# A change to a kernel

A Trainium2 kernel in raw Bass. Each change is traced through the code before it is run; then its result is given, and at the end why.

## The inputs

From the reference program:

~~~python
D_MODEL = 1024
BATCH = 1
SEQ = 256
DEPTH = 2
EPS = 1e-6
D_FF = -(-8 * D_MODEL // (3 * 256)) * 256
POOL_WINDOWS = (2, 4, 8, 16)
POOL_WIDTH = D_MODEL // 2
POOL_GROUP = POOL_WIDTH // len(POOL_WINDOWS)
HGRN_HEADS = 4
HGRN_DK = 128
HGRN_DV = (D_MODEL // 2) // HGRN_HEADS
HGRN_CHUNK = 64
HGRN_KW = HGRN_HEADS * HGRN_DK
HGRN_VW = HGRN_HEADS * HGRN_DV
HYB_IN = POOL_WIDTH + 2 * HGRN_KW + 2 * HGRN_VW
HYB_OUT = POOL_WIDTH + HGRN_VW
DIL_GROUPS = ((128, 1), (512, 4), (2048, 16))
ATT_HEADS_PER_GROUP = 8
ATT_HEAD_DIM = 64
ATT_GROUP_WIDTH = ATT_HEADS_PER_GROUP * ATT_HEAD_DIM
N_ATT_HEADS = len(DIL_GROUPS) * ATT_HEADS_PER_GROUP
ATT_QKV = 3 * len(DIL_GROUPS) * ATT_GROUP_WIDTH
ATT_OUT = ATT_GROUP_WIDTH
REL_BUCKETS = 32
REL_MAX_DIST = 2048
N_HYB = (DEPTH + 1) // 2
N_ATT = DEPTH // 2
D_MIX = D_MODEL
FOX_HEADS = 8
FOX_HEAD_DIM = 64
FOX_WIDTH = FOX_HEADS * FOX_HEAD_DIM
Q_BLOCK = 128
S5_WIDTH = D_MIX - FOX_WIDTH
S5_GROUP = 16
S5_STATE = 64
def setup_inputs(seed=0):
    out = dict(first_inputs(seed))
    for name, value in second_inputs(seed + 1).items():
        if name != "x":
            out[name + "_2"] = value
    return out
def setup_inputs(seed=0):
    import zlib
    import numpy as np
    out = dict(_drawn_inputs(seed))
    spreads = {}
    factors = {'s5_a_re_2': 64.0,
     's5_a_im_2': 33.464,
     's5_log_dt_2': 41.136,
     's5_b_re_2': 40.496,
     's5_b_im_2': 38.424,
     's5_c_re_2': 51.176,
     's5_c_im_2': 43.112,
     's5_b_glu_2': 52.529,
     'mlstm_conv_b_2': 27.375,
     'mlstm_i_bias_2': 36.987,
     'moe_b_group_2': 22.079,
     'moe_b_expert_2': 26.955}
    for name, (base, spread) in spreads.items():
        noise = np.random.default_rng([zlib.crc32(name.encode()), seed]).standard_normal(out[name].shape)
        drawn = base * np.exp(spread * noise) if base else spread * noise
        out[name] = jnp.asarray(drawn.astype(out[name].dtype))
    for name, factor in factors.items():
        out[name] = (out[name] * factor).astype(out[name].dtype)
    return out
~~~

## The kernel

This version passes the check below. Parts that the changes do not touch are left out, as marked.

~~~python
import math
from contextlib import ExitStack
import numpy as np
import concourse.bass as bass
from concourse import mybir
ALU = mybir.AluOpType
ACTF = mybir.ActivationFunctionType
F32 = mybir.dt.float32
F32R = mybir.dt.float32r
I32 = mybir.dt.int32
AX = mybir.AxisListType
P = 128
S = 256
# ... lines 14 to 18 left out
LOOK = 3
NFAR = 7
NJOB = 5
NTURN = 4 * NJOB
ARENA = 16128
# ... lines 24 to 37 left out
    out, at = {}, 0
# ... lines 39 to 52 left out
        for at, count in ranges:
# ... lines 54 to 109 left out
PLAN, FIRST = weight_plan()
# ... lines 111 to 116 left out
STAGES = list(FIRST)
# ... lines 118 to 122 left out
    at = 1
# ... lines 124 to 139 left out
        at = last + (4 if p < 5 else 5)
# ... lines 141 to 148 left out
    piece.update((x, 22) for x in ADA_BEHIND_LEVELS)
    place, count, before, load = [], [], [], {}
# ... lines 151 to 177 left out
    place, count, before = [], [], []
    last, times, near, far = {}, {}, 0, 0
    for n, (_, kind, _, _, _) in enumerate(PLAN):
# ... lines 181 to 195 left out
        self.sem, self.n = sem, 0
# ... lines 197 to 206 left out
        sem, n = u.free
# ... lines 208 to 210 left out
    def wait(self, at=None):
        sem, n = at or self.last
        self.e.wait_ge(sem, n)
class Use:
    def __init__(self, b, fill, free, before, piece):
        self.b, self.fill, self.free, self.before, self.piece = b, fill, free, before, piece
class Ring:
    def __init__(self, base, fill, free):
        self.base, self.fill, self.free = base, fill, free
        size = len(fill)
        self.i, self.filled, self.freed, self.prior, self.uses = 0, [0] * size, [0] * size, [None] * size, {}
# ... lines 222 to 225 left out
        before = []
# ... lines 227 to 240 left out
        self.uses[tag] = u
        return u
def v3(ap, n):
    return ap.rearrange("p (a b) -> p a b", a=n)
# ... lines 245 to 252 left out
        self.t, self.at, self.end = t, at, end
    def take(self, n):
        at = self.at
# ... lines 256 to 258 left out
def build(nc, a, out):
    ctx = ExitStack()
    with ctx:
# ... lines 262 to 273 left out
        XT = sb("XT", 2048)
# ... lines 275 to 281 left out
        AD = sb("AD", 2048)
        T1R = rounded("T1R", 2048)
        T1 = sb("T1", 2048)
        T2R = rounded("T2R", 2048)
        T2 = sb("T2", 2048)
# ... lines 287 to 290 left out
        ARR = rounded("ARR", ARENA)
        AR = sb("AR", ARENA)
        MC = sb("MC", 168)
# ... lines 294 to 299 left out
        s_glu, s_out, s_gate, s_lnrow = (sig(f"s_{n}_landed") for n in ("glu", "out", "gaterow", "lnrow"))
# ... lines 301 to 305 left out
        s_sq, s_t2, s_xl, s_diag, s_mu = (sig(f"s_{n}_made") for n in ("sq", "t2", "xl", "diag", "mu"))
        s_xn, s_v, s_y, s_upd, s_fin = (sig(f"s_{n}_made") for n in ("xn", "v", "y", "upd", "fin"))
        s_gh, s_gl = sig("s_gh_made"), sig("s_gl_made")
        ring = Ring(0, [sig(f"s_bank{i}_filled").sem for i in range(4)], [sig(f"s_bank{i}_free").sem for i in range(4)])
# ... lines 310 to 313 left out
        def par(name, a0=0, n=None, p=P):
            at, w = PO[name]
            n = w - a0 if n is None else n
            return PR[0:p, at + a0:at + a0 + n]
        def cst(name, a0=0, n=None, p=P):
            at, w = CO[name]
            n = w - a0 if n is None else n
            return CT[0:p, at + a0:at + a0 + n]
        ident, onesd = cst("ident"), cst("onesd")
        xh, xl = v3(XH[:, :], 8), v3(XL[:, :], 8)
        gh, gl = v3(GH[:, :], 8), v3(GL[:, :], 8)
        t2 = v3(T2[:, :], 8)
        junk, diag = T2[:, :], v3(T2[:, 1792:2048], 2)
        post_row = (T1[:, 1536:2048], T2[:, 1536:2048])
        ln_g, ln_b = AD[:, 0:1024], AD[:, 1024:2048]
        csil, csil_d = SM[:, 8:16], SM[:, 0:8]
        st_post, st_pre, st_ln = (MC[:, 96 + 24 * i:120 + 24 * i] for i in range(3))
        def bank(b, lo=0, hi=512, p=P, p0=0):
            t = PSA if b < 4 else PSB
            o = (b % 4) * 512
            return t[p0:p0 + p, o + lo:o + hi]
        def quarter(t, b):
            return t[:, 512 * b:512 * b + 512]
# ... lines 337 to 347 left out
        ends = sorted(list(FIRST.values())[1:] + [len(PLAN)])
        def used(n):
            stage = sum(1 for x in ends if x <= n)
            if n + 1 in ends:
                return s_y.sem, 4 * (stage + 1)
            return s_used.sem, n + 1 - stage
        GLB, at = {}, 0
# ... lines 355 to 358 left out
        STAGE = {n: i for i, n in enumerate(FIRST)}
# ... lines 360 to 371 left out
        ada_at += [AR[:, x:x + 1024] for x in range(2048, 15360, 1024)] + [T1[:, 0:1024]]
# ... lines 373 to 385 left out
        aSb = [T1[:, 0:768], T1[:, 768:1536], T2[:, 0:768]]
        aot = T1[:, 768:1792]
        r = Region(AR, 0, ARENA)
        YS, fqf, fuf = (v3(r.take(1024), 4) for _ in range(3))
# ... lines 390 to 393 left out
        fSb, fpts = [r.take(256) for _ in range(3)], [r.take(256) for _ in range(2)]
        sC, sS = ([v3(r.take(1024), 4) for _ in range(4)] for _ in range(2))
        s5c = [r.take(16) for _ in range(13)]
# ... lines 397 to 401 left out
        Br, Bi, sGr, sGi = (v3(x, 4) for x in (T1[:, 0:1024], T1[:, 1024:2048], T2[:, 0:1024], T2[:, 1024:2048]))
# ... lines 403 to 405 left out
        mqk = [v3(r.take(2048), 8) for _ in range(2)]
        mvt, mog = v3(r.take(2048), 2), v3(r.take(2048), 8)
        mpad, macc = [r.take(260) for _ in range(4)], [r.take(256) for _ in range(4)]
        mlf, mg, mmr, mwk = (r.take(256)[0:8, :] for _ in range(4))
        mSb, mDb = [r.take(256) for _ in range(3)], [r.take(256) for _ in range(2)]
        mpts = [r.take(256) for _ in range(2)]
        mnm, mem = SM[:, 500:532], SM[:, 532:564]
# ... lines 413 to 419 stand in the diff
        r = Region(AR, r.at, 15376)
# ... lines 421 to 426 stand in the diff
            sm_at[0] += n
            return SM[:, sm_at[0] - n:sm_at[0]]
        rl = v3(SM[:, 600:640], 2)
        r_m1, r_g4, r_ex, r_sm, r_ow, r_gv = (small(2), v3(small(8), 2), v3(small(8), 2), small(2), v3(small(16), 2),
                                              small(2))
# ... lines 432 to 437 left out
        r_c, r_zero, r_end, r_base, r_le = (small(4) for _ in range(5))
        r_qq, r_q, r_a, r_tf = v3(small(8), 2), small(2), small(1), small(NJOB)
        etab = [small(8) for _ in range(2)]
        eshare_at = sm_at[0]
        eshare = v4(small(32), 2, 4)
        ecount = [eshare[:, 0, 0, :]] + [small(4) for _ in range(NJOB - 2)] + [eshare[:, 1, 3, :]]
        r_tile, r_job = small(NJOB).bitcast(I32), small(NJOB).bitcast(I32)
# ... lines 445 to 461 left out
        s_eol = sig("s_eout_low_made")
        s_ta, s_lg, s_upa = (sig(f"s_{n}_made") for n in ("first_t2", "logits", "first_upd"))
        s_oh, s_gam, s_pick, s_xhj, s_xlj = (sig(f"s_{n}_made") for n in ("onehot", "groups", "pick", "xhj", "xlj"))
        s_sil, s_acc, s_eout, s_xp = (sig(f"s_{n}_made") for n in ("sil", "acc", "eout", "xp"))
        s_mix, s_share, s_ecount = (sig(f"s_{n}_made") for n in ("mix", "share", "ecount"))
        def psb_free(stage):
            if stage == 0:
                return []
            return [(s_xn.sem, 4 * stage)] if stage <= 4 else [(s_v.sem, 4 * (stage - 4))]
        block = ctx.enter_context(nc.Block())
        @block.tensor
        def _(e):
            taken = [0]
            def mm(o, l, r, start, stop, skip=False):
                return e.matmul(o, l, r, start=start, stop=stop, skip_group_check=skip)
# ... lines 477 to 480 left out
            def use(tag, k=1, of=ring, fill=None, free=None):
                u = of.take(tag, taken[0] - 1, k, fill, free)
                for sem, n in u.before:
                    e.wait_ge(sem, n)
                return u
            def busy(count):
                prior = ring.prior[ring.i]
                if prior:
                    e.wait_ge(*prior)
                for _ in range(count):
                    mm(bank(ring.base + ring.i, 0, 256), ident, cst("hm", 0, 256), True, True)
# ... lines 492 to 552 left out
            def down(i, made, first, last):
                n, h, l = piece()
                e.wait_ge(s_gl.sem, made)
                for b in range(4):
                    ts, fs = slice(b // 2 * P, b // 2 * P + P), slice(b % 2 * 512, b % 2 * 512 + 512)
                    t = mm3(bank(4 + b), gh[:, i, ts], gl[:, i, ts], h[:, fs], l[:, fs], first, last)
                    if last:
                        t.then_inc(s_y.sem, 1)
                if not last:
                    t.then_inc(s_used.sem, 1)
            def down_by_tiles(rows, made, last):
                ps = []
                for m in range(2):
                    ts = slice(m * P, m * P + P)
                    for x, i in enumerate(rows):
                        end = last and x == len(rows) - 1
                        if m == 0:
                            ps.append(piece())
                            e.wait_ge(s_gl.sem, made[x])
                        n, h, l = ps[x]
                        for half in range(2):
                            fs = slice(half * 512, half * 512 + 512)
                            t = mm3(bank(4 + 2 * m + half), gh[:, i, ts], gl[:, i, ts], h[:, fs], l[:, fs], False, end)
                            if end:
                                t.then_inc(s_y.sem, 1)
                        if m and not end:
                            t.then_inc(s_used.sem, 1)
            def into_features(stage, src, by, ready, each=1):
                st = STAGE[stage]
                for j in range(8):
                    o = j % each * 256
                    if o == 0:
                        u = use(("tp", st, j), free=(s_t2.sem, 8 * st + j + each))
                    if j % 4 == 0:
                        e.wait_ge(*ready[j // 4])
                    for m in range(2):
                        to, part = bank(u.b, o + m * P, o + m * P + P), src[:, m * 1024 + j * P:m * 1024 + j * P + P]
                        t = e.transpose(to, part, ident) if by is None else mm(to, part, by[m], True, True)
                    if j % each == each - 1:
                        t.then_inc(u.fill[0], 1)
            def pre(n):
                if n:
                    busy(17)
                into_features(STAGES[n], XT, (diag[:, 0, :], diag[:, 1, :]), [(s_diag.sem, 2 * n + 2)] * 2, 1 if n else 2)
            def wait_sums_read(stage):
# ... lines 598 to 612 stand in the diff
                            at = m * 1024 + (j + x) * P
# ... lines 614 to 627 stand in the diff
                u = use(("pt", i), 1 if n <= 4 else 2, of=pring)
                e.wait_ge(*made)
                for x in range(n):
                    t = e.transpose(bank(u.b + x // 4, (x % 4) * P, (x % 4) * P + P), src[:, x * P:(x + 1) * P], ident)
                t.then_inc(u.fill[0], 1)
            def turn_out(stage, src, tiles):
                us = [use((stage, "tf", f), free=(s_gl.sem, GLB[stage] + f // 2 + 1)) for f in range(0, 4, 2)]
                for m in range(2):
                    e.wait_ge(s_ot.sem, tiles + m + 1)
                    for f in range(4):
                        u = us[f // 2]
                        t = e.transpose(bank(u.b, f % 2 * 256 + m * P, f % 2 * 256 + m * P + P),
                                        src[:, m * 512 + f * P:m * 512 + (f + 1) * P], ident)
# ... lines 641 to 644 left out
            busy(14)
            shifts = use(("ada", 1), of=pring)
            e.wait_ge(s_csil.sem, 1)
            for x in ADA_BY_PE:
# ... lines 649 to 653 left out
                for f in range(8):
                    mm(bank(shifts.b, f, f + 1), ada_at[ADA_PLACE[x]][:, f * P:(f + 1) * P], csil[:, x - 8:x - 7],
                       x == ADA_BY_PE[0] and f == 0, False, skip=True)
            e.wait_ge(s_adastep.sem, ada_count(15))
            for f in range(8):
                t = mm(bank(shifts.b, f, f + 1), accs[1][:, f * P:(f + 1) * P], onesd[:, 0:1], False, f == 7, skip=True)
# ... lines 660 to 668 left out
            for s in range(2):
                u = use(("pp", s))
# ... lines 671 to 724 left out
            u = use("rb", 2, free=(s_yh.sem, 1))
# ... lines 726 to 734 left out
            def gated(stage, n, aside):
                for i in range(n + 1):
# ... lines 737 to 741 left out
                    if i:
                        if i == 1:
                            aside(-1)
                            wait_sums_read(STAGE[stage])
# ... lines 746 to 791 left out
            wait_sums_read(STAGE["att"])
# ... lines 793 to 821 left out
            into_features("fox", XT, None, [(s_xn.sem, 15), (s_xn.sem, 16)])
            u = use("fgate")
            e.wait_ge(s_foxg.sem, 16)
            for k in range(8):
                e.wait_ge(s_t2.sem, 8 * STAGE["fox"] + k + 1)
# ... lines 827 to 863 left out
            wait_sums_read(STAGE["fox"])
            e.wait_ge(s_rows.sem, 4)
            def fox_scores(i):
# ... lines 867 to 870 left out
                u = use(("fs", i), free=(s_exp.sem, 16 + i + 1))
                mm(bank(u.b, n - P, n), ident, cst("causal"), True, False, skip=True)
                t = mm(bank(u.b, 0, n), fq_at[h % 2][:, h // 2, qt * P:qt * P + P], fk_at[h % 2][:, h // 2, 0:n],
                       False, True, skip=True)
# ... lines 875 to 930 left out
            def gather(l, tile):
                u = use((("moe", l), "in", tile), 2, free=(s_xlj.sem, 4 * l + 2 * tile + 2))
# ... lines 933 to 939 left out
            def places(l, tile):
                u = use((("moe", l), "places", tile), 2)
                e.wait_ge(s_rd.sem, l + 1)
                for m in range(2):
                    e.transpose(bank(u.b, m * P, m * P + P), epick[tile][:, m * P:m * P + P], ident)
# ... lines 945 to 947 left out
            def moe(l):
                stage = ("moe", l)
                def gate_and_up(u, i, part):
# ... lines 951 to 953 left out
                    if j in (0, NJOB - 1):
                        tile = j // (NJOB - 1)
# ... lines 956 to 958 left out
                    else:
                        jh, jl = emix[(j - 1) % 2]
                        if i % 4 == part == 0:
                            e.wait_ge(s_mix.sem, 2 * (NJOB - 2) * l + 2 * j)
# ... lines 963 to 966 left out
                def turn_product(i):
                    u = use((stage, "turned", i), free=(s_gl.sem, GLB[stage] + i + 1))
                    e.wait_ge(*ring.uses[stage, "gu", i].free)
                    for x in range(2):
                        t = e.transpose(bank(u.b, x * P, x * P + P), etmp[i % 2][:, x * P:x * P + P], ident)
                    t.then_inc(u.fill[0], 1)
                def expert_down(i):
                    j, x = divmod(i, 4)
                    if x == 0:
                        wait_sums_read(STAGE[stage])
                        if j >= 2:
                            e.wait_ge(s_eol.sem, 2 * NJOB * l + 2 * j - 2)
                    for kk in range(2):
# ... lines 980 to 982 left out
                        for half in range(2):
                            fs = slice(512 * half, 512 * half + 512)
                            t = mm3(bank(4 + 2 * (j % 2) + half), gh[:, g, 0:P], gl[:, g, 0:P], h[:, fs], lo[:, fs],
                                    x == kk == 0, x == 3 and kk == 1)
                            if x == 3 and kk == 1 and (half == 0 or i == NTURN - 1):
# ... lines 988 to 1001 stand in the diff
                busy(6)
                for i in range(NTURN + 1):
                    j, x = divmod(i, 4)
                    if i < NTURN:
                        u = use((stage, "gu", i), fill=used(taken[0] + 3))
# ... lines 1007 to 1013 left out
                    if i == 0:
                        places(l, 0)
                    if i == 1:
                        gather(l, 1)
# ... lines 1018 to 1033 stand in the diff
                o = 64 * (k // 4) + 8 * (k % 4)
                return mlsg[:, o:o + 40]
            u = use("mgate", free=(s_mg.sem, 2))
            e.wait_ge(s_mlsg.sem, 64)
            for k in range(8):
                e.wait_ge(s_t2.sem, 8 * STAGE["mls"] + k + 1)
                t = mm(bank(u.b, 0, 256, p=40), mls_gates(k), t2[:, k, :], k == 0, k == 7)
# ... lines 1041 to 1048 left out
            def mls_scores(i):
                h, qt = divmod(i, 2)
                n = (qt + 1) * P
                if i % 4 == 0:
                    if i:
                        busy(4)
                    e.wait_ge(s_silu.sem, i + 4)
                u = use(("ms", i))
                mm(bank(u.b, 0, n), mqk[0][:, h, qt * P:qt * P + P], mqk[1][:, h, 0:n], True, True)
                mm(bank(u.b, 256 + n - P, 256 + n), ident, cst("causal"), True, False, skip=True)
                t = mm(bank(u.b, 256, 256 + n), row_of(h, 8), mg[:, 0:n], False, True, skip=True)
# ... lines 1060 to 1075 left out
            u = use("mgt")
# ... lines 1077 to 1081 left out
            wait_sums_read(STAGE["mls"])
# ... lines 1083 to 1104 left out
        def _(e):
            A = Own(e, s_act)
            high, known = [0], [0]
            def act(o, i, f, bias=0.0, scale=1.0, accum=None):
                if accum is None:
                    return e.activation(o, i, f, bias=bias, scale=scale)
                return e.activation(o, i, f, bias=bias, scale=scale, accum_out=accum)
            def hi_to(n):
                while high[0] <= min(n, KNOWN[known[0]]):
                    m = high[0]
                    high[0] += 1
                    e.wait_ge(s_raw[RAW_PLACE[m]].sem, 16 * RAW_COUNT[m])
                    if m >= NSPLIT:
                        sem, k = used(m - NSPLIT)
                        e.wait_ge(sem, k)
                    A(e.copy(hi_slot(m), raw_slot(m)), s_hi)
            def filled(u):
                if u.piece >= 0:
                    hi_to(u.piece + LOOK)
                e.wait_ge(*u.fill)
            def stage_done(stage, j):
                hi_to(ends[STAGE[stage]] - 1 + LOOK)
                e.wait_ge(s_y.sem, 4 * STAGE[stage] + j + 1)
            def square(out, src, sum_, bias=0.0):
                A(act(out, src, ACTF.Square, bias=bias, scale=1.0 / 32.0, accum=sum_), s_sq)
            def keep_features(st, j, scale, bias):
                each = 1 if st else 2
                u = ring.uses["tp", st, j - j % each]
                filled(u)
                A(act(t2[:, j, :], bank(u.b, j % each * 256, j % each * 256 + 256), ACTF.Identity, bias=bias, scale=scale),
                  s_t2)
            def pre(n):
                for b in range(4):
                    if n:
                        e.wait_ge(s_xn.sem, 4 * (n - 1) + b + 1)
                    square(quarter(junk, b), quarter(XT, b), st_pre[:, b:b + 1])
                shift, sc = MC[:, n * 24:n * 24 + 8], MC[:, n * 24 + 8:n * 24 + 16]
                if n == 0:
                    hi_to(0)
                e.wait_ge(*(ring if n else pring).uses["ada", ADA_PARTS.index((n, 0))].free)
                for j in range(8):
                    if n == 0 and j == 4:
                        hi_to(1)
                    keep_features(n, j, sc[:, j:j + 1], shift[:, j:j + 1])
            def post(n, stage):
                for b in range(4):
                    stage_done(stage, b)
# ... lines 1152 to 1185 stand in the diff
                if i % 16 >= 2:
                    e.wait_ge(s_val.sem, val)
                o = (u.b - 4) * 512
                e.copy(dst[:, 0:n * P], PSB[:, o:o + n * P]).then_inc(u.free[0], 1)
            def high_out(stage):
# ... lines 1191 to 1195 left out
            A(act(csil, par("c"), ACTF.Silu), s_csil)
            e.wait_ge(s_e0.sem, 1)
            A(act(h_e0, h_e0, ACTF.Exp), s_ahyb)
            e.wait_ge(s_x.sem, 32)
            pre(0)
            for s in range(2):
                u = ring.uses["q", s]
                filled(u)
                A.frees(act(Qh[:, s * 512:(s + 1) * 512], bank(u.b), ACTF.Silu), u)
            for s in range(2):
                u = ring.uses["f", s]
                filled(u)
                act(Fh[:, s * 512:(s + 1) * 512], bank(u.b), ACTF.Sigmoid)
                A.frees(act(Kh[:, s * 512:(s + 1) * 512], bank(u.b), ACTF.Sigmoid, scale=-1.0), u)
            for s in range(2):
                u = ring.uses["pp", s]
                filled(u)
                act(YP[:, 2 * s, :], bank(u.b, 0, 256), ACTF.Copy, scale=par("pscale", 2 * s, 1))
                A.frees(act(YP[:, 2 * s + 1, :], bank(u.b, 256, 512), ACTF.Copy, scale=par("pscale", 2 * s + 1, 1)), u)
# ... lines 1215 to 1221 left out
            for s in range(2):
                u = ring.uses["g", s]
                filled(u)
                A.frees(act(Sg[:, s * 512:(s + 1) * 512], bank(u.b), ACTF.Silu), u)
# ... lines 1226 to 1396 left out
            def moe(l):
# ... lines 1398 to 1420 left out
                def keep_sums(j):
                    n = FIRST[stage] + 24 * j + (27 if j < NJOB - 1 else 23)
                    hi_to(n + LOOK)
                    for half in range(2):
                        if half and j < NJOB - 1:
                            e.wait_ge(*used(n))
                        else:
                            e.wait_ge(s_acc.sem, (NJOB + 1) * l + j + half + 1)
                        A(e.copy(quarter(eouts[j][0], half), bank(4 + 2 * (j % 2) + half)), s_eout)
                for m in range(2):
                    if m:
                        e.wait_ge(s_upd.sem, 2 * l + 1)
                    else:
                        e.wait_ge(s_upa.sem, 2 * l + 1)
                    tile = slice(m * 1024, m * 1024 + 1024)
                    A(e.copy(v3(T1[:, tile], 8), XT[:, tile].rearrange("p (q k) -> p k q", k=8)), s_xp)
                known[0] = l + 1
                hi_to(FIRST[stage])
                e.wait_ge(s_rx.sem, 2 * l + 1)
                A(act(r_ex, r_g4, ACTF.Exp), s_ra)
                hi_to(FIRST[stage] + 2)
                gathered(0)
                e.wait_ge(s_rx.sem, 2 * l + 2)
                A(act(r_p2, r_p2, ACTF.Exp), s_ra)
                for i in range(NTURN + 1):
# ... lines 1446 to 1451 left out
                    if i < NTURN:
                        u = ring.uses[stage, "gu", i]
                        filled(u)
                        A(act(etmp[i % 2], bank(u.b, 0, 256), ACTF.Silu), s_sil)
# ... lines 1456 to 1462 left out
                    if i == 3:
                        shared(1)
                    if x == 1 and 0 < j < NJOB - 2:
                        mixed(j + 1)
                        shared(j + 1)
# ... lines 1468 to 1474 stand in the diff
                for x in range(2):
                    c = 4 * p + 2 * kind + x
                    if c >= 4:
                        e.wait_ge(s_conv.sem, c - 3)
                    A(e.copy(mpad[c % 4][:, 3:259], bank(u.b, x * 256, x * 256 + 256)), s_pad)
            def silus(p):
                for c in range(4 * p, 4 * p + 4):
                    if c < 4:
                        hi_to(FIRST["mls"] + 6 + c)
                    e.wait_ge(s_conv.sem, c + 1)
                    A(act(mqk[c % 4 // 2][:, 2 * p + c % 2, :], macc[c % 4], ACTF.Silu), s_silu)
            def open_gates(p):
                u = ring.uses["mo", p]
                filled(u)
                A.frees(act(mog[:, 2 * p:2 * p + 2, :], v3(bank(u.b), 2), ACTF.Sigmoid), u)
            hi_to(FIRST["mls"] + 4)
# ... lines 1491 to 1494 left out
            hi_to(ring.uses["mqk", 0, 1].piece + LOOK)
# ... lines 1496 to 1498 left out
            hi_to(u.piece + LOOK)
            e.wait_ge(*u.free)
            A(act(mem, mnm, ACTF.Exp), s_em)
            for i in range(17):
                if i < 16:
# ... lines 1504 to 1509 left out
                    A(act(mDb[i % 2][:, 0:n], bank(u.b, 256, 256 + n), ACTF.Exp,
# ... lines 1511 to 1516 left out
                    silus(i // 4 + 1)
                    open_gates(i // 4 + 1)
            for x in range(2):
                hi_to(ends[STAGE["mls"]] - 8 - 1 + LOOK)
                e.wait_ge(s_mh.sem, 2 * x + 2)
# ... lines 1522 to 1528 stand in the diff
            low, known = [0], [0]
            meanwhile, later = [], []
            def ts(o, i, s1, s2, op0, op1=None):
                if op1 is None:
                    return e.tensor_scalar(o, i, s1, None, op0)
                return e.tensor_scalar(o, i, s1, s2, op0, op1)
            def stt(o, i, s, j, op0, op1):
                return e.scalar_tensor_tensor(out=o, in0=i, scalar=s, in1=j, op0=op0, op1=op1)
# ... lines 1537 to 1542 left out
            def lo_to(n):
                while low[0] <= min(n, KNOWN[known[0]]):
                    m = low[0]
                    low[0] += 1
                    e.wait_ge(s_hi.sem, m + 1)
                    V(tt(lo_slot(m), raw_slot(m), hi_slot(m).bitcast(F32), ALU.subtract), s_lo)
                    for x in ADA_STEP.get(m, ()):
                        ada_step(x)
                    if m in ADA_END:
                        ada_end(ADA_END[m])
                    for g in meanwhile:
                        next(g, None)
            def filled(u):
                if u.piece >= 0:
                    lo_to(u.piece + LOOK)
                e.wait_ge(*u.fill)
            def stage_done(stage, j):
                lo_to(ends[STAGE[stage]] - 2 + LOOK)
                e.wait_ge(s_y.sem, 4 * STAGE[stage] + j + 1)
            def ada_step(x):
# ... lines 1563 to 1568 left out
                else:
                    e.wait_ge(s_adastep.sem, ada_count(x) - 1)
                    V(stt(acc, w, csil_d[:, k:k + 1], acc, ALU.mult, ALU.add), s_adastep)
# ... lines 1572 to 1589 left out
            def rsqrt(v, y, t, sig=None):
                c = math.sqrt(0.375)
                V.wait()
                V(ts(y.bitcast(I32), v.bitcast(I32), -0.5, RSQRT_SEED, ALU.mult, ALU.add))
                V.wait()
                V(tt(t, y, y, ALU.mult))
                V.wait()
                V(stt(t, t, c, v, ALU.mult, ALU.mult))
                V.wait()
                V(stt(t, t, -1.25 / c, t, ALU.add, ALU.mult))
                V.wait()
                V(stt(y, t, 1.875, y, ALU.add, ALU.mult))
                V.wait()
                V(tt(t, y, y, ALU.mult))
                V.wait()
                V(stt(t, t, -0.5, v, ALU.mult, ALU.mult))
                V.wait()
                V(stt(y, t, 1.5, y, ALU.add, ALU.mult), sig)
            def rms(st, made):
                v, y, t = st[:, 12:14], st[:, 14:16], st[:, 16:18]
                s = v3(st[:, 0:4], 2)
                e.wait_ge(s_sq.sem, made)
# ... lines 1612 to 1614 left out
            def diagonals(y):
                V.wait()
                for m in range(2):
                    V(ts(diag[:, m, :], ident, y[:, m:m + 1], None, ALU.mult), s_diag)
            def split_features(st):
                at = [None] * 8
                for j in range(8 + 1):
                    if j < 8:
                        e.wait_ge(s_t2.sem, 8 * st + j + 1)
                        at[j] = V(e.tensor_copy(xh[:, j, :], t2[:, j, :]))
                    i = j - 1
                    if i >= 0:
                        V.wait(at[i])
                        V(tt(xl[:, i, :], t2[:, i, :], xh[:, i, :].bitcast(F32), ALU.subtract), s_xl)
            def pre(n):
                diagonals(rms(st_pre, 8 * n + 4))
                if n:
                    lo_to(ends[n - 1] - 1 + LOOK)
                split_features(n)
            def post(n, stage):
                V.wait()
                for b in range(4):
                    stage_done(stage, b)
                    e.wait_ge(s_sq.sem, 8 * n + 4 + b + 1)
                    V(tt(quarter(T1, b), bank(4 + b), quarter(RS, b % 2), ALU.mult))
                y = rms(st_post, 8 * n + 8)
                V.wait()
                for b in range(4):
                    V(stt(quarter(XT, b), quarter(T1, b), y[:, b // 2:b // 2 + 1], quarter(XT, b),
                          ALU.mult, ALU.add), s_xn)
                if n == 3:
                    lo_to(ends[n] - 1 + LOOK)
                    split_features(4)
            def normed(k, y):
                e.wait_ge(s_lnrow.sem, 32 * (k + 1))
                for m in range(2):
                    tile = slice(m * 1024, m * 1024 + 1024)
                    V(stt(XT[:, tile], T1[:, tile], y[:, m:m + 1], ln_g, ALU.mult, ALU.mult))
                    yield
                    V.wait()
                    V(tt(XT[:, tile], XT[:, tile], ln_b, ALU.add), s_upd if m else s_upa)
                    yield
            def residual(k, b):
                sums = st_ln[:, 0:4]
                e.wait_ge(s_y.sem, 4 * (4 + k) + b + 1)
                ps = bank(ring.uses[("moe", k // 2), "back", b].b if k % 2 else 4 + b)
                V(e.scalar_tensor_tensor(out=quarter(XT, b), in0=quarter(XT, b), scalar=DN_ALPHA, in1=ps,
                                         op0=ALU.mult, op1=ALU.add, accum_out=sums[:, b:b + 1]), s_v)
            def mean(m):
                sums, mu, nmu, scaled = st_ln[:, 0:4], st_ln[:, 4:6], st_ln[:, 10:12], st_ln[:, 6:8]
                V.wait()
                V(tt(mu[:, m:m + 1], sums[:, 2 * m:2 * m + 1], sums[:, 2 * m + 1:2 * m + 2], ALU.add))
                V.wait()
                V(ts(nmu[:, m:m + 1], mu[:, m:m + 1], -1.0 / D, None, ALU.mult))
                V(ts(scaled[:, m:m + 1], mu[:, m:m + 1], -1.0 / (32.0 * D), None, ALU.mult), s_mu)
            def layer_norm_by_tiles(k):
                lo_to(ends[4 + k] - 1 + LOOK)
                if k:
# ... lines 1673 to 1725 stand in the diff
            e.wait_ge(s_in.sem, 32)
            e.wait_ge(s_csil.sem, 1)
            V(ts(csil_d, csil, float(D), None, ALU.mult))
            V(tt(h_e0, par("lbl"), par("lbl"), ALU.subtract), s_e0)
            V.wait()
            for x in range(4):
                ada_step(x)
            diagonals(rms(st_pre, 4))
# ... lines 1734 to 1737 left out
            lo_to(0)
            split_features(0)
# ... lines 1740 to 2196 left out
            def gathered(l, tile):
                u = ring.uses[("moe", l), "in", tile]
                filled(u)
                for half in range(2):
                    e.wait_ge(s_xhj.sem, 4 * l + 2 * tile + half + 1)
                    xs = (slice(None), slice(4 * half, 4 * half + 4), slice(tile * P, tile * P + P))
                    V(tt(xl[xs], v3(bank(u.b + half), 4), xh[xs].bitcast(F32), ALU.subtract), s_xlj)
            def placed(l, tile):
                u = ring.uses[("moe", l), "places", tile]
                lo_to(u.piece + LOOK)
                e.wait_ge(*u.free)
                V(tt(eshare[:, tile], wide(etab[tile][:, 0:4], 4), rep(etab[tile][:, 4:8], 4), ALU.mult), s_share)
            def low_sums(l, j):
                n = FIRST["moe", l] + 24 * j + (27 if j < NJOB - 1 else 23)
                lo_to(n + LOOK)
                for half in range(2):
                    e.wait_ge(s_eout.sem, 2 * NJOB * l + 2 * j + half + 1)
                    V(tt(quarter(eouts[j][1], half), bank(4 + 2 * (j % 2) + half),
                         quarter(eouts[j][0], half).bitcast(F32), ALU.subtract), s_eol)
            def moe(l):
                stage = ("moe", l)
                route(l)
                for i in range(NTURN + 1):
# ... lines 2220 to 2227 left out
                    if i < NTURN:
# ... lines 2229 to 2234 left out
                        if x == 0 and 0 < j < NJOB - 1:
                            e.wait_ge(s_ecount.sem, (NJOB - 2) * l + j)
                        V.frees(stt(etmp[i % 2], etmp[i % 2], ecount[j][:, x:x + 1], bank(u.b, 256, 512),
                                    ALU.mult, ALU.mult), u)
                    if i == 1:
                        gathered(l, 1)
                    if i == 2:
                        placed(l, 1)
# ... lines 2243 to 2249 stand in the diff
                e.wait_ge(s_pad.sem, c + 1)
                if c >= 4:
                    e.wait_ge(s_silu.sem, c - 3)
                acc, at = macc[c % 4], c % 4 // 2 * 8 + 2 * p + c % 2
                V(ts(acc, mpad[c % 4][:, 0:256], par("convw", at, 1), par("convb", at, 1), ALU.mult, ALU.add))
                for w in range(1, 4):
                    V.wait()
                    t = stt(acc, mpad[c % 4][:, w:w + 256], par("convw", w * 16 + at, 1), acc, ALU.mult, ALU.add)
# ... lines 2258 to 2264 left out
            V(ts(mlf, bank(u.b, 0, 256, p=8), par("fb", 2, 1, p=8), None, ALU.add), s_mg)
# ... lines 2266 to 2274 left out
            V(stt(mg, mg, par("fb", 1, 1, p=8), mwk, ALU.add, ALU.subtract))
# ... lines 2276 to 2282 left out
            meanwhile.extend(later)
# ... lines 2284 to 2287 left out
            def heads_out(h):
                lo_to(ring.uses["ms", 2 * h + 3].piece + LOOK)
# ... lines 2290 to 2292 left out
            for i in range(16):
# ... lines 2294 to 2306 left out
                V(stt(d, mden[:, i:i + 1], -1.0, mden[:, i:i + 1], ALU.mult, ALU.max))
# ... lines 2308 to 2317 left out
                    keep_values(i // 4 + 1)
                if i % 4 == 1 and i >= 5:
                    heads_out((i - 5) // 2)
            heads_out(6)
            for x in range(2):
# ... lines 2323 to 2329 stand in the diff
            e.wait_ge(s_y.sem, 12)
            G(e.memset(blk, 0.0), s_s5p)
        @block.sync
        def _(e):
            def load_raw(n):
                name, kind, at, c, half = PLAN[n]
                if RAW_BEFORE[n] is not None:
                    e.wait_ge(s_lo.sem, RAW_BEFORE[n] + 1)
                dst, landed = raw_slot(n), s_raw[RAW_PLACE[n]]
                if kind in "mn" and n == FIRST["moe", at[0]] + NRAW:
                    e.wait_ge(s_y.sem, 4 * STAGE["moe", at[0]])
                if kind in "mn" and at[1] in (0, NJOB - 1):
                    x = 4 * (at[1] // (NJOB - 1) * 3) + at[2]
# ... lines 2343 to 2366 left out
            def load_ada(x):
# ... lines 2368 to 2371 left out
                elif ADA_BEFORE[x] is not None:
# ... lines 2373 to 2377 left out
                elif i >= 22:
                    e.wait_ge(s_y.sem, 4)
# ... lines 2380 to 2389 left out
            def norm_rows(k):
                if k:
                    e.wait_ge(s_upd.sem, k)
# ... lines 2393 to 2401 left out
            for m in range(2):
                e.dma_start(XT[:, m * 1024:(m + 1) * 1024], a["x"][m * P:(m + 1) * P, :]).then_inc(s_x.sem, 16)
# ... lines 2404 to 2412 left out
            for n in range(len(PLAN)):
# ... lines 2414 to 2416 left out
                if n + NRAW == FIRST["ffn", 0] + 6:
                    e.wait_ge(s_y.sem, 4)
# ... lines 2419 to 2426 left out
                if n + NRAW == FIRST["fox"] - 8:
                    e.wait_ge(s_y.sem, 12)
# ... lines 2429 to 2443 left out
            for b in range(4):
                e.wait_ge(s_fin.sem, b + 1)
                e.dma_start(out[b // 2 * P:b // 2 * P + P, b % 2 * 512:b % 2 * 512 + 512], quarter(XT, b)).then_inc(
                    s_out.sem, 16)
            e.wait_ge(s_out.sem, 64)
def shape_constants():
# ... lines 2450 to 2452 left out
        at, n = CO[name]
# ... lines 2454 to 2457 left out
    hm = []
# ... lines 2459 to 2497 left out
        at, n = PO[name]
# ... lines 2499 to 2525 left out
    at = AO["relb"][0]
# ... lines 2527 to 2545 left out
~~~

## The check

Each version is built for the chip and then run in the instruction-level simulator with its race detector on. The run must end, and the outputs must be finite and agree with the reference within bounds. A version can fail by a data race, a semaphore race, a deadlock, NaN or inf, wrong values, a read of memory that it has not written, or a refusal by the build. The simulator fills memory that was never written with NaN and refuses most reads of bytes that still belong to an earlier tile. The race detector takes semaphore waits and drains, with what follows from them, as order. Queue order serves between TensorE's matmuls and transposes, except in the row-tile case below; on another engine it does not order a compute instruction's write after an earlier compute instruction's read, whatever the distance. It also counts as data races, when nothing orders them, two engines on one PSUM bank and 32-partition quadrant, reads included; two matmuls from different row tiles of one tiling mode into one bank and quadrant; and two Pool instructions in which different Q7 cores both read or both write the same 16 partitions, the cores being counted from each operand's start partition. A wait on an engine's compute instruction covers its earlier compute instructions. Most reads of SBUF or PSUM bytes last written under another tensor's name are refused, padding included.

## Change 1, to the kernel above

~~~diff
--- before.py
+++ after.py
@@ -413,7 +413,7 @@
         mden, mrd = SM[:, 564:580], SM[:, 580:596]
         r = Region(ARR, 0, ARENA)
         eouts = [(r.take(1024), r.take(1024)) for _ in range(3)] + [
-            (t[:, 0:1024], t[:, 1024:2048]) for t in (T2R, T1R)]
+            (t[:, 0:1024], t[:, 1024:2048]) for t in (T2R,)]
         eperm_at = r.at
         eperm = [r.take(256) for _ in range(NJOB)]
         etmp = [AR[:, 15504 + 256 * x:15760 + 256 * x] for x in range(2)]
@@ -421,6 +421,7 @@
         epick = [r.take(256) for _ in range(2)]
         upper = r.take(128)
         emix = [(v3(GH[:, 1024:2048], 8), v3(GL[:, 1024:2048], 8)), (v3(T1R[:, 0:1024], 8), v3(T1R[:, 1024:2048], 8))]
+        eouts.append((ARR[:, r.at:r.at + 1024], ARR[:, r.at + 1024:r.at + 2048]))
         eraw = [r.take(1024) for _ in range(NFAR)]
         sm_at = [640]
         def small(n):
@@ -598,15 +599,29 @@
                 for sem, n in psb_free(stage):
                     e.wait_ge(sem, n)
             def layer_norm(k):
-                busy(9)
-                into_features(STAGES[5 + k], T1, (diag[:, 0, :], diag[:, 1, :]), [(s_diag.sem, 8 + 2 * k + 2)] * 2)
+                st = STAGE[STAGES[5 + k]]
+                for m in range(2):
+                    each = 2 if m else 4
+                    for j in range(0, 8, each):
+                        u = use(("tp", st, m, j),
+                                free=(s_t2.sem, 8 * st + j + each) if m else (s_ta.sem, 8 * k + j + each))
+                        if j == 0:
+                            e.wait_ge(s_diag.sem, 8 + 2 * k + m + 1)
+                        for x in range(each):
+                            at = m * 1024 + (j + x) * P
+                            t = mm(bank(u.b, x * P, x * P + P), T1[:, at:at + P], diag[:, m, :], True, True)
+                        t.then_inc(u.fill[0], 1)
+                    if m == 0:
+                        e.wait_ge(s_ta.sem, 8 * k + 4)
+                        for _ in range(4):
+                            mm(bank(5, 0, 256), ident, cst("hm", 0, 256), True, True)
             def layer_norm_and_logits(k):
                 l = k // 2
                 st = STAGE["moe", l]
                 wr = v3(par("wr", l * 160, 160), 8)
                 for m in range(2):
                     for j in range(0, 8, 2):
-                        u = use(("tp", st, m, j), free=(s_t2.sem, 8 * st + j + 2) if m else (s_ta.sem, 8 * l + j + 2))
+                        u = use(("tp", st, m, j), free=(s_t2.sem, 8 * st + j + 2) if m else (s_ta.sem, 8 * k + j + 2))
                         if j == 0:
                             e.wait_ge(s_diag.sem, 8 + 2 * k + m + 1)
                         for x in range(2):
@@ -614,14 +629,14 @@
                             t = mm(bank(u.b, x * P, x * P + P), T1[:, at:at + P], diag[:, m, :], True, True)
                         t.then_inc(u.fill[0], 1)
                     if m == 0:
-                        e.wait_ge(s_ta.sem, 8 * l + 1)
+                        e.wait_ge(s_ta.sem, 8 * k + 1)
                         for _ in range(4):
                             mm(bank(5, 0, 256), ident, cst("hm", 0, 256), True, True)
                     for j in range(8):
                         if m:
                             e.wait_ge(s_t2.sem, 8 * st + j + 1)
                         else:
-                            e.wait_ge(s_ta.sem, 8 * l + j + 1)
+                            e.wait_ge(s_ta.sem, 8 * k + j + 1)
                         t = mm(bank(4, m * 20, m * 20 + 20), t2[:, j, m * P:m * P + P], wr[:, j, :], j == 0, j == 7)
                     t.then_inc(s_lg.sem, 1)
             def turn(i, src, n, made):
@@ -988,14 +1003,18 @@
                                 t.then_inc(s_acc.sem, 1)
                         if i < NTURN - 1 or kk == 0:
                             t.then_inc(used(n)[0], 1)
-                def put_back(j, low, made):
-                    for b in range(4):
-                        u = ring.uses[stage, "back", b]
-                        e.wait_ge(made.sem, 2 * NJOB * l + 2 * j + b % 2 + 1)
-                        t = mm(bank(u.b), eperm[j][:, b // 2 * P:b // 2 * P + P], quarter(eouts[j][low], b % 2),
-                               j == low == 0, low == 1 and j == NJOB - 1, skip=True)
-                        if low and j == NJOB - 1:
-                            t.then_inc(s_y.sem, 1)
+                def open_back(b):
+                    use((stage, "back", b), fill=(s_y.sem, 4 * STAGE[stage] + b + 1),
+                        free=(s_v.sem, 4 * (2 * l + 1) + b + 1))
+                def put_back(b, jobs):
+                    u = ring.uses[stage, "back", b]
+                    for j in jobs:
+                        for low, made in enumerate((s_eout, s_eol)):
+                            e.wait_ge(made.sem, 2 * NJOB * l + 2 * j + b % 2 + 1)
+                            t = mm(bank(u.b), eperm[j][:, b // 2 * P:b // 2 * P + P], quarter(eouts[j][low], b % 2),
+                                   j == low == 0, low == 1 and j == NJOB - 1, skip=True)
+                    if j == NJOB - 1:
+                        t.then_inc(s_y.sem, 1)
                 ranks(l)
                 busy(4)
                 gather(l, 0)
@@ -1018,16 +1037,17 @@
                     if i == 2:
                         places(l, 1)
                     if i == NTURN:
-                        for b in range(4):
-                            use((stage, "back", b), fill=(s_y.sem, 4 * STAGE[stage] + b + 1),
-                                free=(s_v.sem, 4 * (2 * l + 1) + b + 1))
-                        for j in range(NJOB - 1):
-                            put_back(j, 0, s_eout)
-                            put_back(j, 1, s_eol)
+                        open_back(0)
+                        put_back(0, range(NJOB - 1))
                     if i:
                         expert_down(i - 1)
-                put_back(NJOB - 1, 0, s_eout)
-                put_back(NJOB - 1, 1, s_eol)
+                open_back(1)
+                put_back(1, range(NJOB - 1))
+                for b in range(2):
+                    put_back(b, [NJOB - 1])
+                for b in range(2, 4):
+                    open_back(b)
+                    put_back(b, range(NJOB))
             moe(0)
             layer_norm(1)
             def mls_gates(k):
@@ -1152,34 +1172,30 @@
                     square(quarter(junk, b), bank(4 + b), st_post[:, b:b + 1])
             def layer_norm_by_tiles(k):
                 hi_to(ends[4 + k] - 1 + LOOK)
-                l = k // 2
-                st = STAGE["moe", l]
+                st = STAGE[STAGES[5 + k]] if k < 3 else None
                 def squares(m):
                     e.wait_ge(s_mu.sem, 2 * k + m + 1)
                     square(PSB[:, m * 1024:m * 1024 + 1024], XT[:, m * 1024:m * 1024 + 1024], st_ln[:, 8 + m:9 + m],
                            st_ln[:, 6 + m:7 + m])
-                def keep(m, j):
-                    u = ring.uses["tp", st, m, j - j % 2]
+                def keep(m, j, each=2):
+                    u = ring.uses["tp", st, m, j - j % each]
                     filled(u)
-                    A(act(t2[:, j, m * P:m * P + P], bank(u.b, j % 2 * P, j % 2 * P + P), ACTF.Identity,
+                    A(act(t2[:, j, m * P:m * P + P], bank(u.b, j % each * P, j % each * P + P), ACTF.Identity,
                           bias=par("lnb", k * 8 + j, 1), scale=par("lng", k * 8 + j, 1)), s_t2 if m else s_ta)
                 squares(0)
-                for j in range(2):
-                    keep(0, j)
+                if k % 2 == 0:
+                    for j in range(2):
+                        keep(0, j)
                 squares(1)
-                for j in range(2, 8):
-                    keep(0, j)
-                for j in range(8):
-                    keep(1, j)
-            def layer_norm(k):
-                hi_to(ends[4 + k] - 1 + LOOK)
-                for m in range(2):
-                    e.wait_ge(s_mu.sem, 2 * k + m + 1)
-                    square(junk[:, m * 1024:m * 1024 + 1024], XT[:, m * 1024:m * 1024 + 1024], st_ln[:, 8 + m:9 + m],
-                           st_ln[:, 6 + m:7 + m])
+                if k % 2 == 0:
+                    for j in range(2, 8):
+                        keep(0, j)
+                if k == 1:
+                    for j in range(8):
+                        keep(0, j, 4)
                 if k < 3:
                     for j in range(8):
-                        keep_features(5 + k, j, par("lng", k * 8 + j, 1), par("lnb", k * 8 + j, 1))
+                        keep(1, j)
             def keep_turned(i, n, dst, val):
                 u = pring.uses["pt", i]
                 filled(u)
@@ -1468,7 +1484,7 @@
                     if i and x == 0:
                         keep_sums(j - 1)
             moe(0)
-            layer_norm(1)
+            layer_norm_by_tiles(1)
             def pad(p, kind):
                 u = ring.uses["mqk", p, kind]
                 filled(u)
@@ -1522,7 +1538,7 @@
                 A(e.copy(gh[:, 4 * x:4 * x + 4, :], mog[:, 4 * x:4 * x + 4, :]), s_gh)
             layer_norm_by_tiles(2)
             moe(1)
-            layer_norm(3)
+            layer_norm_by_tiles(3)
         @block.vector
         def _(e):
             V = Own(e, s_dve)
@@ -1673,53 +1689,46 @@
                     e.wait_ge(s_upd.sem, k)
                 nmu, s = st_ln[:, 10:12], st_ln[:, 8:10]
                 v, y, t = st_ln[:, 12:14], st_ln[:, 14:16], st_ln[:, 16:18]
+                def centred(m, gain):
+                    tile, by = slice(m * 1024, m * 1024 + 1024), nmu[:, m:m + 1]
+                    if gain is None:
+                        V(ts(T1[:, tile], XT[:, tile], by, None, ALU.add))
+                    else:
+                        V(stt(T1[:, tile], XT[:, tile], by, gain, ALU.add, ALU.mult))
+                def scales(m):
+                    at = slice(m, m + 1)
+                    e.wait_ge(s_sq.sem, 32 + 2 * k + m + 1)
+                    V(ts(v[:, at], s[:, at], 1e-5, None, ALU.add))
+                    rsqrt(v[:, at], y[:, at], t[:, at])
+                    V.wait()
+                def finished(m):
+                    for b in (2 * m, 2 * m + 1):
+                        V(stt(quarter(XT, b), quarter(T1, b), y[:, m:m + 1], quarter(ln_b, b % 2), ALU.mult, ALU.add),
+                          s_fin)
+                if k == 3:
+                    e.wait_ge(s_lnrow.sem, 32 * (k + 1))
                 for m in range(2):
                     residual(k, 2 * m)
                     residual(k, 2 * m + 1)
                     mean(m)
                     V.wait()
-                    tile, at = slice(m * 1024, m * 1024 + 1024), slice(m, m + 1)
-                    V(ts(T1[:, tile], XT[:, tile], nmu[:, at], None, ALU.add))
-                    e.wait_ge(s_sq.sem, 32 + 2 * k + m + 1)
-                    V(ts(v[:, at], s[:, at], 1e-5, None, ALU.add))
-                    rsqrt(v[:, at], y[:, at], t[:, at])
-                    V.wait()
-                    V(ts(diag[:, m, :], ident, y[:, at], None, ALU.mult), s_diag)
+                    if m and k == 3:
+                        finished(0)
+                    centred(m, ln_g if k == 3 else None)
+                    scales(m)
+                    if k < 3:
+                        V(ts(diag[:, m, :], ident, y[:, m:m + 1], None, ALU.mult), s_diag)
+                if k == 3:
+                    finished(1)
+                    return
+                if k == 1:
+                    split_features(5 + k)
+                    later.append(normed(k, y))
+                    return
                 rest = normed(k, y)
                 for _ in range(3):
                     next(rest)
                 later.append(rest)
-            def layer_norm(k):
-                lo_to(ends[4 + k] - 1 + LOOK)
-                if k:
-                    e.wait_ge(s_upd.sem, k)
-                nmu, s = st_ln[:, 10:12], st_ln[:, 8:10]
-                v, y, t = st_ln[:, 12:14], st_ln[:, 14:16], st_ln[:, 16:18]
-                for b in range(4):
-                    residual(k, b)
-                    if b % 2:
-                        mean(b // 2)
-                V.wait()
-                if k == 3:
-                    e.wait_ge(s_lnrow.sem, 32 * (k + 1))
-                for m in range(2):
-                    tile = slice(m * 1024, m * 1024 + 1024)
-                    if k < 3:
-                        V(ts(T1[:, tile], XT[:, tile], nmu[:, m:m + 1], None, ALU.add))
-                    else:
-                        V(stt(T1[:, tile], XT[:, tile], nmu[:, m:m + 1], ln_g, ALU.add, ALU.mult))
-                e.wait_ge(s_sq.sem, 32 + 2 * k + 2)
-                V(ts(v, s, 1e-5, None, ALU.add))
-                rsqrt(v, y, t)
-                if k == 1:
-                    diagonals(y)
-                    split_features(5 + k)
-                    later.append(normed(k, y))
-                    return
-                V.wait()
-                for b in range(4):
-                    V(stt(quarter(XT, b), quarter(T1, b), y[:, b // 2:b // 2 + 1], quarter(ln_b, b % 2),
-                          ALU.mult, ALU.add), s_fin)
             def low_of(made, a_, b_, src):
                 e.wait_ge(s_gh.sem, made)
                 V(tt(gl[:, a_:b_, :], src, gh[:, a_:b_, :].bitcast(F32), ALU.subtract), s_gl)
@@ -2243,7 +2252,7 @@
                     if i and x == 0:
                         low_sums(l, j - 1)
             moe(0)
-            layer_norm(1)
+            layer_norm_by_tiles(1)
             def conv(c):
                 p = c // 4
                 lo_to(FIRST["mls"] + 5 + c if c < 4 else ring.uses["mqk", p, c % 4 // 2].piece + LOOK)
@@ -2323,7 +2332,7 @@
                 low_of(GLB["mls"] + x + 1, 4 * x, 4 * x + 4, mog[:, 4 * x:4 * x + 4, :])
             layer_norm_by_tiles(2)
             moe(1)
-            layer_norm(3)
+            layer_norm_by_tiles(3)
         @block.gpsimd
         def _(e):
             G = Own(e, s_pool)
~~~

### Trace

1. The hunks in order.
   - `eouts`: entry 3 stays on T2R. Entry 4 leaves T1R for ARR columns `r.at` to `r.at+2048`, where the first two `eraw` slots lie.
   - PE `layer_norm`: built per tile with tags `("tp", st, m, j)`, four transposed features per bank for tile 0 and two for tile 1. It waits on `s_diag` and `s_ta`, and runs filler on bank 5.
   - PE `layer_norm_and_logits`: `s_ta` base goes from 8l to 8k.
   - PE `put_back`: changes from job-major to bank-major, with `open_back(b)` one at a time.
   - PE loop end: bank 0 first, then bank 1, then job 4 for banks 0 and 1, then all of banks 2 and 3.
   - ACT: `layer_norm_by_tiles` serves k = 0..3, and squares go to PSB instead of `junk` (T2).
   - DVE: `layer_norm_by_tiles` serves k = 0..3, with `centred`, `scales` and `finished`. The call sites follow.

2. New place of `eouts[4]`. The old regions run `Region(ARR, 0, ARENA)` and then `Region(AR, r.at, 15376)`, continuing at the same offset, so AR and ARR name one range of bytes. `eraw` 0 and 1 therefore share bytes with `eouts[4]`. Is a raw slot still read when ACT writes it? `keep_sums(4)` waits for `s_acc`, raised by the last matmuls of job 4. Those matmuls consume the high and low pieces of the final weights, so the splits that read the moe raw slots precede them. DMAs into those slots for the stage feed the same splits. For moe(1), the raw load at `FIRST + NRAW` waits for `s_y` of the earlier stage. The raw places of the mls pieces are left out. No fault follows from the printed lines.

3. `s_ta` counts. k = 0 gives 1..8, k = 1 gives 9..16, and k = 2 gives 17..24. The waits are 8k+j+1 in the logits and 8k+j+each, 8k+4 in `layer_norm`. ACT raises `s_ta` eight times in each of these three, in that order. The counts agree.

4. `s_sq` and `s_mu`. Each k raises `s_mu` twice and `s_sq` twice, as before, so `32 + 2*k + m + 1` is met by `squares(m)`. ACT waits for `s_mu` at 2k+m+1 and DVE raises it in `mean(m)` before `scales(m)`. No cycle arises.

5. PSB as the target of squares. `squares(0)` writes banks 4 and 5, where job 4 accumulated (`4 + 2*(4%2)`). DVE's `low_sums` of job 4 precedes its `mean(0)` by way of `s_eol`, then PE, then `s_y`. Banks 6 and 7 held job 3, read earlier still. The PE filler on bank 5 waits for `s_ta` at 8k+4; for k = 1 that follows both squares on ACT. The bank accesses are ordered.

6. `put_back` order for k = 1, l = 0. When i = NTURN, bank 0 gets jobs 0..3, then `expert_down(19)`. Then bank 1 gets jobs 0..3, and banks 0 and 1 get job 4, each raising `s_y`. Only after that come `open_back(2)`, `put_back(2, range(5))`, `open_back(3)` and `put_back(3, range(5))`. Formerly every bank had jobs 0..3 before the first `s_y` increment. Now banks 2 and 3 read all `eouts`, T2R included, after `s_y` has announced banks 0 and 1.

7. What does DVE do after banks 0 and 1? `residual(1, 0)` and `residual(1, 1)` wait for `s_y` at 4·5+1 = 21 and 22. `mean(0)` and `centred(0, None)` follow; the latter writes T1[:, 0:1024], which `eouts` no longer uses. That is safe. `scales(0)` waits for `s_sq` at 35, raised by ACT's `squares(0)`, which waits only for `s_mu` at 3. Then comes
   `V(ts(diag[:, m, :], ident, y[:, m:m + 1], None, ALU.mult), s_diag)`
   with m = 0.

8. Where is `diag`? `junk, diag = T2[:, :], v3(T2[:, 1792:2048], 2)`, so `diag[:, 0, :]` is T2 columns 1792..1919. `eouts[3]` is `(T2R[:, 0:1024], T2R[:, 1024:2048])`. T2R is declared beside T2 as ARR is beside AR, and the move of `eouts[4]` out of T1R fits T1 and T1R being one memory too. `put_back(3, ...)` at j = 3, low = 1 reads `quarter(eouts[3][1], 1)`, T2R columns 1536..2047. The DVE write falls inside that read.

9. Does any line order them? For the PE read to precede the DVE write, DVE would need `s_y` at 24 or something later on PE. Its `residual(1, 2)` and `residual(1, 3)` come with m = 1, after the write of `diag[0]`. ACT's `squares(0)` needs no PE progress past `s_y` = 22. In the other direction, PE waits in `put_back(3)` are on `s_eout` and `s_eol`, all raised long before. `open_back` waits at most for a bank's earlier reader, not for this DVE write.

10. Could the weight splitting order them? DVE opens with `lo_to(ends[5] - 1 + LOOK)` and ACT with the matching `hi_to`. `hi_to(m)` may wait for `used(m - NSPLIT)`, and `used` of a stage's last piece is `s_y` at 4·(stage+1). But in `keep_sums(4)`, n = FIRST+119, the last piece of 120, and `hi_to(n + LOOK)` already runs there, before the `s_eout` copies that the four back sums need. A wait for the full `s_y` there would stop the passing kernel. `low_sums(4)` has the same `lo_to`. So these calls add no such wait, and the pair stays unordered.

11. ACT's writes of t2 for k = 1 come after `filled(u)` of the new `tp` banks. PE fills those after all of `put_back`, so they are ordered. For k = 3 no `diag` is written; `finished(0)` writes XT, which PE does not read in `put_back`. The fault is confined to k = 1.

12. Ranking. The certain finding is the DVE write of `diag[0]` against the PE read of `eouts[3]` low columns for bank 3 (both unordered, same bytes) in the layer norm after moe(0). If DVE were to win, the read would also meet bytes under another name, but PE has only about twenty matmuls left while DVE and ACT run a chain of dependent operations, so PE likely reads first. Either way the detector should report the missing order: a data race is the forecast.

Verdict before the run: it fails with a data race (chance of passing: 6 in 100).

### Result

The version failed with a data race.

~~~text
RaceCondition: Single-core race (core 0)
WRITE(T2) without proper synchronization with prior op READ(T2R) which is PE instruction #6300, but this WRITE is only synchronized with PE instructions through #6282.
Prior Instruction I-7431 :  PE Matmult wait:S[s_eout_low_made]>=8 out=[dt.float32@PSA_set+1024:[[2048, 128], [1, 512]]] in=[dt.float32r@T2R_set+1536:[[2048, 128], [1, 512]], dt.float32r@ARR_set+7040:[[16128, 128], [1, 128]]] start_tensor_calc=False stop_tensor_calc=False tile_size=(128, 128) tile_position=(0, 0) 
Current Instruction I-15228 : DVE TensorScalarPtr wait:S[s_dve_step]>=404 out=[dt.float32@T2_set+1792:[[2048, 128], [1, 128]]] in=[dt.float32@CT_set:[[1558, 128], [1, 128]], dt.float32@MC_set+158:[[168, 128], [1, 1]]] op0=AluOpType.mult reverse0=False op1=AluOpType.bypass reverse1=False apply_transpose=False is_tensor_scalar_addr=False is_scalar_tensor_tensor=False is_tensor_tensor_scan=False negate_second_output=False  update:S[s_diag_made]++1
~~~

## Trying a fix

Steps 8 and 9 found it: PE #6300 is bank 3's job 3 low read of `T2R` 1536..2047, while DVE's `diag[0]` write at `T2` 1792 knows PE only through #6282. DVE must await `s_y` 24 there; PE's own queue consumes `diag[0]` only after those reads.

~~~diff
--- before.py
+++ after.py
@@ -1717,4 +1717,6 @@
                     centred(m, ln_g if k == 3 else None)
                     scales(m)
+                    if k == 1:
+                        e.wait_ge(s_y.sem, 4 * (4 + k) + 4)
                     if k < 3:
                         V(ts(diag[:, m, :], ident, y[:, m:m + 1], None, ALU.mult), s_diag)
~~~

The last matmul of bank 3 raises `s_y` to 24 after all reads of `eouts[3]`, so the `diag[0]` write is then ordered. PE reaches that matmul on sums already made and on banks freed earlier, so no cycle should arise. The remaining risk is a second fault behind this one, above all `eouts[4]` over `eraw` and the mls buffers, whose `mpad` clearing is left out. The order found elsewhere outweighs it. Chance of passing: 80 in 100.

The patched version passed the check.

The run confirms that the added wait closes the pair and that no second fault hid behind it under the check; the patched version was not run on a chip. It cures the fault. "DVE must await `s_y` 24 there" is too strong: PE could instead sum jobs 0 to 3 into bank 3 before bank 1's last increment. The wait gives up an overlap: `residual(1, 2)`, which needs 23, now also waits for 24 in DVE's queue.

## Why change 1 failed

The rule is the checker's: a write on one engine must be ordered after another engine's earlier read of the same bytes, by a wait or drain or by what follows from them, whichever name the bytes go by. Before the change, the old `layer_norm` took all four residuals, up to the full `s_y` count of the stage, before `diagonals(y)`, and jobs 0 to 3 were summed into every bank before any increment.

The Trainium skill's architecture page says engines run in parallel and synchronise only through semaphores, calling unsynced access a real hazard. On a chip nothing keeps the write from landing before bank 3's read and spoiling its sum; this was not run.

The trace in hindsight. Steps 8 and 9 decided it, and they hold: the first gave the shared bytes, the second the `s_y` count of 22 that is all DVE needs before the write. Step 8 had to infer that `T2` and `T2R` are one memory, since their declaring helpers are left out; the message confirms it by setting a `T2` write against a `T2R` read.

Step 2 on the raw slots and step 10 on the splits rest partly on left-out lines: the plan, and the stage length behind "the last piece of 120". The message settles step 10's doubt, since no split wait ordered the pair. The patched version, which keeps the new place of `eouts[4]`, shows no fault there under the check.

To carry over. When a reduction is reordered so that its first banks signal completion before the last banks are summed, list the buffers the later sums still read, and test each write that the early signal lets another engine make, aliases under other names included.
